# A change to a kernel

A Trainium2 kernel in raw Bass. Each change is traced through the code before it is run; then its result is given, and at the end why.

## The inputs

From the reference program:

~~~python
D_MODEL = 1024
BATCH = 1
SEQ = 512
DEPTH = 1
DEC_BATCH = 1
DEC_SEQ = 256
PAST_LEN = 128
HEAD_DIM = 64
N_HEADS_A = 8
N_HEADS_B = 8
N_KV_B = 2
WIDTH_A = N_HEADS_A * HEAD_DIM
WIDTH_B = N_HEADS_B * HEAD_DIM
KV_WIDTH_B = N_KV_B * HEAD_DIM
MIX_WIDTH = WIDTH_A + WIDTH_B
DILATED_PATTERNS = ((128, 1), (512, 4), (2048, 16))
GRID_W = 64
ROPE_THETA = 10000.0
Q_BLOCK = 128
LN_EPS = 1e-5
RMS_EPS = 1e-6
NEG_BIG = -1e30
DEEPNORM_ALPHA = (2.0 * DEPTH) ** 0.25
DEEPNORM_BETA = (8.0 * DEPTH) ** -0.25
IN_SIZES = (WIDTH_A, WIDTH_A, WIDTH_A, WIDTH_A, WIDTH_B, KV_WIDTH_B, KV_WIDTH_B, WIDTH_B)
IN_WIDTH = 4 * WIDTH_A + 2 * WIDTH_B + 2 * KV_WIDTH_B
IN_SPLITS = tuple(int(v) for v in np.cumsum(IN_SIZES)[:-1])
kernel_name = "hymba_dilated_gqa_axial_encoder"
_drawn_inputs = setup_inputs
def setup_inputs(seed: int = 0) -> dict:
    key = jax.random.key(seed)
    ks = jax.random.split(key, 8)
    x_prompt = jax.random.normal(ks[0], (BATCH, SEQ, D_MODEL), jnp.float32)
    x_sample = jax.random.normal(ks[1], (DEC_BATCH, DEC_SEQ, D_MODEL), jnp.float32)
    col_scale = np.concatenate([
        np.ones(WIDTH_A), np.ones(WIDTH_A), np.full(WIDTH_A, DEEPNORM_BETA), np.ones(WIDTH_A),
        np.ones(WIDTH_B), np.ones(KV_WIDTH_B), np.full(KV_WIDTH_B, DEEPNORM_BETA), np.ones(WIDTH_B),
    ]).astype(np.float32)
    w_in = jax.random.normal(ks[2], (DEPTH, D_MODEL, IN_WIDTH), jnp.float32) * (D_MODEL ** -0.5)
    w_in = w_in * jnp.asarray(col_scale)[None, None, :]
    w_out = jax.random.normal(ks[3], (DEPTH, MIX_WIDTH, D_MODEL), jnp.float32) * (MIX_WIDTH ** -0.5) * DEEPNORM_BETA
    q_norm = 1.0 + 0.02 * jax.random.normal(ks[4], (DEPTH, HEAD_DIM), jnp.float32)
    k_norm = 1.0 + 0.02 * jax.random.normal(ks[5], (DEPTH, HEAD_DIM), jnp.float32)
    ln_g = 1.0 + 0.02 * jax.random.normal(ks[6], (DEPTH, D_MODEL), jnp.float32)
    ln_b = 0.02 * jax.random.normal(ks[7], (DEPTH, D_MODEL), jnp.float32)
    return {"x_prompt": x_prompt, "x_sample": x_sample, "w_in": w_in, "w_out": w_out,
            "q_norm": q_norm, "k_norm": k_norm, "ln_g": ln_g, "ln_b": ln_b}
def setup_inputs(seed=0):
    import zlib
    import numpy as np
    out = dict(_drawn_inputs(seed))
    spreads = {}
    factors = {'q_norm': 27.684, 'k_norm': 22.899, 'ln_g': 7.48, 'ln_b': 7.843}
    for name, (base, spread) in spreads.items():
        noise = np.random.default_rng([zlib.crc32(name.encode()), seed]).standard_normal(out[name].shape)
        drawn = base * np.exp(spread * noise) if base else spread * noise
        out[name] = __import__('jax').numpy.asarray(drawn.astype(out[name].dtype))
    for name, factor in factors.items():
        out[name] = (out[name] * factor).astype(out[name].dtype)
    return out
~~~

## The kernel

This version passes the check below. Parts that the changes do not touch are left out, as marked.

~~~python
import math
from contextlib import ExitStack
import numpy as np
import concourse.bass as bass
from concourse import mybir
F32 = mybir.dt.float32
F32R = mybir.dt.float32r
ALU = mybir.AluOpType
ACT = mybir.ActivationFunctionType
AX = mybir.AxisListType
P = 128
D_MODEL = 1024
SEQ, DEC_SEQ = 512, 256
HEAD_DIM = 64
N_HEADS_A, N_HEADS_B, N_KV_B = 8, 8, 2
WIDTH_A, WIDTH_B, KV_WIDTH = N_HEADS_A * HEAD_DIM, N_HEADS_B * HEAD_DIM, N_KV_B * HEAD_DIM
DILATED_PATTERNS = ((128, 1), (512, 4), (2048, 16))
GRID_W = 64
ROPE_THETA = 10000.0
LN_EPS, RMS_EPS = 1e-5, 1e-6
ALPHA = 2.0 ** 0.25
SCALE = HEAD_DIM ** -0.5
NEG_BIG = -1e30
QT = SEQ // P
ST = DEC_SEQ // P
TILES = QT + ST
TOK = TILES * P
KT = D_MODEL // P
CW = 256
HPC = CW // HEAD_DIM
IN_WIDTH = 4 * WIDTH_A + 2 * WIDTH_B + 2 * KV_WIDTH
IN_CHUNKS, OUT_CHUNKS = IN_WIDTH // CW, D_MODEL // CW
COL = dict(qa=0, ka=WIDTH_A, va=2 * WIDTH_A, qb=3 * WIDTH_A, kb=3 * WIDTH_A + WIDTH_B,
           vb=3 * WIDTH_A + WIDTH_B + KV_WIDTH)
H_WIDTH = COL["vb"] + KV_WIDTH
CHUNKS = IN_CHUNKS + OUT_CHUNKS
ORDER = [10, 8, 11, 9, 12, 0, 2, 4, 6, 1, 3, 5, 7]
KEYS_B = 10
ALONE = 3
NORM, ROPE, VALUE, GATE = range(4)
KIND = {8: NORM, 9: NORM, 10: NORM, 11: GATE, 12: GATE, 0: ROPE, 1: ROPE, 2: ROPE, 3: ROPE,
        4: VALUE, 5: VALUE, 6: GATE, 7: GATE}
HOME = {10: COL["kb"], 8: COL["qb"], 9: COL["qb"] + CW, 11: 4, 12: 6, 0: 0, 1: CW, 2: 2 * CW, 3: 3 * CW,
        4: 4 * CW, 5: 5 * CW, 6: 0, 7: 2}
SLICES = KT // 2
RAW = 2
RING = 6
HEADS = N_HEADS_B + N_HEADS_A
UNITS = QT + 1
NU = HEADS * UNITS
GROUPS = QT // 2 + 1
PRING = 4
CONSTS_AFTER = 3
DVE_LOW_CHUNKS = (0, 1, 2, 3)
LAG = 3
STEPS = NU + LAG + 1
SPLIT_STEPS = (73, 75, 77, 79, 80, 81, 82)
OUT_IN_DRAIN = 4
BESIDE = ((0, 3), (5, 9), (55, 44), (62, 50), (65, 52), (72, 54))
MASK_W = (QT - 1) * P + SEQ
C_IDENT, C_MASK = 0, P
C_COSA = C_MASK + MASK_W
C_SINA = C_COSA + QT * HEAD_DIM
C_COSB = C_SINA + QT * HEAD_DIM
C_SINB = C_COSB + QT * HEAD_DIM
C_W = C_SINB + QT * HEAD_DIM
def shape_constants():
    c = np.zeros((P, C_W), np.float32)
    c[:, C_IDENT:C_IDENT + P] = np.eye(P, dtype=np.float32)
    dist = np.arange(P)[:, None] - np.arange(MASK_W)[None, :] + (QT - 1) * P
    count = sum(((dist % dil == 0) & (abs(dist) <= dil * (window // (2 * dil)))).astype(np.int64)
                for window, dil in DILATED_PATTERNS)
    c[:, C_MASK:C_MASK + MASK_W] = np.where(count > 0, np.log(np.maximum(count, 1)) / SCALE, NEG_BIG)
    def angles(pos, dim):
        inv = 1.0 / (np.float32(ROPE_THETA) ** (np.arange(0, dim, 2, dtype=np.float32) / np.float32(dim)))
        a = pos.astype(np.float32)[:, None] * inv.astype(np.float32)[None, :]
        a = np.concatenate([a, a], -1)
        sign = np.where(np.arange(dim) < dim // 2, -1.0, 1.0)
        return np.cos(a), np.sin(a) * sign
# ... lines 80 to 83 left out
    for at, table in ((C_COSA, cos_a), (C_SINA, sin_a), (C_COSB, cos_b), (C_SINB, sin_b)):
        c[:, at:at + QT * HEAD_DIM] = table.reshape(QT, P, HEAD_DIM).transpose(1, 0, 2).reshape(P, -1)
    return c
def head_columns(j):
    if j < N_HEADS_B:
        kv = j // (N_HEADS_B // N_KV_B)
        return (COL["qb"] + 64 * j, COL["kb"] + 64 * kv, COL["vb"] + 64 * kv,
                (WIDTH_A + 64 * j) // P, kv, False)
    h = j - N_HEADS_B
    return (COL["qa"] + 64 * h, COL["ka"] + 64 * h, COL["va"] + 64 * h, 64 * h // P, N_KV_B + h, True)
def head_rows(j):
    return slice(HEAD_DIM * (j % 2), HEAD_DIM * (j % 2 + 1))
def build(nc, x_prompt, x_sample, w_in, w_out, q_norm, k_norm, ln_g, ln_b, consts, y_prompt, y_sample):
    ctx = ExitStack()
    with ctx:
        def sb(name, shape, dt=F32):
            return ctx.enter_context(nc.sbuf_tensor(name, shape, dt))
        def sem(name):
            return ctx.enter_context(nc.semaphore(name))
        t_hi = sb("t_hi", [P, KT, TOK], F32R)
        t_lo = sb("t_lo", [P, KT, TOK], F32R)
        w_hi = sb("w_hi", [P, RING, 2, CW], F32R)
        w_lo = sb("w_lo", [P, RING, 2, CW], F32R)
# ... lines 107 to 115 left out
        raw = sb("raw", [P, RAW, 2, CW])
# ... lines 117 to 121 left out
        prob = sb("prob", [P, PRING, SEQ])
# ... lines 123 to 125 left out
        den = sb("den", [P, 2, TILES])
        norms = prob[:, 0, 0:2 * HEAD_DIM].rearrange("p (w d) -> p w d", w=2)
        ssq = sb("ssq", [P, 2, TILES, HPC])
        squares = tanh[:].rearrange("p (n c) -> p n c", c=CW)
# ... lines 130 to 136 left out
        stats = cst[:, C_COSB:C_COSB + TILES * OUT_CHUNKS * 6] \
            .rearrange("p (t c s) -> p t c s", c=OUT_CHUNKS, s=6)
        mv = cst[:, C_SINB:C_SINB + TILES * 2].rearrange("p (t s) -> p t s", s=2)
        lnr = cst[:, C_SINB + TILES * 2:C_SINB + TILES * 6].rearrange("p (t s) -> p t s", s=4)
        def table(at, t):
            k = t if t < QT else t - QT
            return cst[:, at + k * HEAD_DIM:at + (k + 1) * HEAD_DIM]
        bank = [ctx.enter_context(nc.psum_tensor(f"bank{i}", [P, 512], F32)) for i in range(8)]
        acc, s_ps, pt_ps, o_ps, t_ps = bank[0:2], bank[2:4], bank[4:6], bank[6], bank[7]
        x_loaded = [sem(f"x_loaded{t}") for t in range(TILES)]
        x_half_loaded, ident_loaded, consts_loaded = sem("x_half_loaded"), sem("ident_loaded"), sem("consts_loaded")
        norms_loaded = sem("norms_loaded")
        raw_loaded = [sem(f"raw_loaded{i}") for i in range(RAW)]
        hi_done = sem("w_hi_done")
        w_lo_pool, w_lo_dve = sem("w_lo_pool"), sem("w_lo_dve")
        tables_ready = sem("tables_ready")
        pool_consts = sem("pool_consts")
        xt_written, xt_hi, xt_lo = sem("xt_written"), sem("xt_hi"), sem("xt_lo")
        acc_ready = sem("acc_ready")
        act_evacuated, dve_evacuated = sem("act_evacuated"), sem("dve_evacuated")
        tanh_done = sem("tanh_done")
        products_ready, rope_added = sem("products_ready"), sem("rope_added")
        squared, summed, rstd_ready, normed = sem("squared"), sem("summed"), sem("rstd_ready"), sem("normed")
        pool_step, dve_step = sem("pool_step"), sem("dve_step")
        t_written, t_hi_done, t_lo_done = sem("t_written"), sem("t_hi_done"), sem("t_lo_done")
        v_split, keys_doubled = sem("v_split"), sem("keys_doubled")
        s_ready, s_masked = sem("s_ready"), sem("s_masked")
        exp_done = sem("exp_done")
        pt_ready, pt_hi_done, pt_lo_done = sem("pt_ready"), sem("pt_hi_done"), sem("pt_lo_done")
        pv_done, low_copied = sem("pv_done"), sem("low_copied")
        den_inverted, scaled, mixed = sem("den_inverted"), sem("scaled"), sem("mixed")
        mix_hi, mix_lo_pool, mix_lo_dve = sem("mix_hi"), sem("mix_lo_pool"), sem("mix_lo_dve")
        slice_used = sem("slice_used")
        xres_loaded = sem("xres_loaded")
        ln_loaded = sem("ln_loaded")
        stats_ready, ln_rstd, ln_normed, ln_scaled, y_ready = (
            sem("stats_ready"), sem("ln_rstd"), sem("ln_normed"), sem("ln_scaled"), sem("y_ready"))
        stored = sem("stored")
        block = ctx.enter_context(nc.Block())
        AHEAD = (IN_CHUNKS + 1) * SLICES + RAW
        def kind_of(c):
            return KIND[ORDER[c]] if c < IN_CHUNKS else None
        parts = [2 * (CW // P) if kind_of(c) == GATE else TILES for c in range(CHUNKS)]
        items = [(c, n) for c in range(CHUNKS) for n in range(parts[c])]
        index = {item: i for i, item in enumerate(items)}
        IN_ITEMS = index[(IN_CHUNKS, 0)]
        evac = []
        n_act = n_dve = n_rot = 0
        for c, n in items:
            n_rot += kind_of(c) in (NORM, ROPE)
            if kind_of(c) in (NORM, VALUE):
                n_act += 1
                evac.append((act_evacuated, n_act))
            elif kind_of(c) == ROPE:
                evac.append((products_ready, n_rot))
            else:
                n_dve += 1
                evac.append((dve_evacuated, n_dve))
        gates = [item for item in items if kind_of(item[0]) == GATE]
        ropes = [item for item in items if kind_of(item[0]) in (NORM, ROPE)]
        norm_chunks = [c for c in range(IN_CHUNKS) if kind_of(c) == NORM]
        beside = [item for item in items if ALONE <= item[0] < IN_CHUNKS]
        def items_before(u):
            for (u0, n0), (u1, n1) in zip(BESIDE, BESIDE[1:]):
                if u <= u1:
                    return n0 + (u - u0) * (n1 - n0) // (u1 - u0)
            return len(beside)
        def items_at(u):
            return beside[items_before(u):items_before(u + 1)]
        first_items = beside[:items_before(0)]
        assert BESIDE[-1][1] == len(beside)
        WIDE = 4
        def accumulator(i):
            return s_ps[i - IN_ITEMS - 2] if IN_ITEMS + 2 <= i < IN_ITEMS + WIDE else acc[i % 2]
        def last_in_bank(i):
            return {IN_ITEMS + WIDE: IN_ITEMS, IN_ITEMS + WIDE + 1: IN_ITEMS + 1}.get(i, i - 2)
        def chunk_end(list_, w_chunk):
            c = ORDER.index(w_chunk)
            return sum(1 for item in list_ if item[0] <= c)
        def copies_through(w_chunk):
            c = ORDER.index(w_chunk)
            return evac[index[(c, parts[c] - 1)]][1]
        def heads_chunk(j, what):
            if j < N_HEADS_B:
                return {"q": 8 + j // HPC, "k": KEYS_B, "v": KEYS_B}[what]
            return {"q": 0, "k": 2, "v": 4}[what] + (j - N_HEADS_B) // HPC
        def late_tiles(c, n):
            return range(n * TILES // parts[c], (n + 1) * TILES // parts[c])
        def slices_at(c, n):
            at = {1: [0], 3: [1], 5: [2, 3]} if parts[c] == TILES else {0: [0], 2: [1], 3: [2, 3]}
            return [(c + 1) * SLICES + s for s in at.get(n, [])]
        def on_dve(g):
            return g % 2 == 1 and (g // SLICES in DVE_LOW_CHUNKS)
        def low_taken(g):
            return (w_lo_dve if on_dve(g) else w_lo_pool), sum(1 for s in range(g + 1) if on_dve(s) == on_dve(g))
        def chunk_source(c):
            if c < IN_CHUNKS:
                w, at, order = w_in, ORDER[c] * CW, list(range(KT))
            else:
                w, at, order = w_out, (c - IN_CHUNKS) * CW, split_order
            return w[:, at:at + CW].rearrange("(k p) n -> p k n", p=P), order
        def x_rows(t):
            return x_prompt[t * P:(t + 1) * P, :] if t < QT else x_sample[(t - QT) * P:(t - QT + 1) * P, :]
        def y_rows(t):
            return y_prompt[t * P:(t + 1) * P, :] if t < QT else y_sample[(t - QT) * P:(t - QT + 1) * P, :]
        own_kv = [j == 0 or head_columns(j)[4] != head_columns(j - 1)[4] for j in range(HEADS)]
        def staging(j):
            return [("q", j)] + ([("k", j)] if own_kv[j] else []) + [("r", j)]
        steps = {u: [] for u in range(STEPS)}
        for j in range(HEADS - 1):
            for n, b in enumerate(staging(j + 1)):
                steps[UNITS * j + (0, 2, 3)[n]].append(b)
        first = staging(0)
        t_count = {}
        for b in first + [b for u in range(STEPS) for b in steps[u]]:
            t_count[b] = len(t_count)
        staged = [t_count[staging(j)[-1]] + 1 for j in range(HEADS)]
        split_order = [*range(N_HEADS_A // 2, KT), *range(N_HEADS_A // 2)]
        split_at = dict(zip(SPLIT_STEPS, split_order))
        def group_of(u):
            j, k = divmod(u, UNITS)
            return GROUPS * j + k // 2
        def groups_at(u):
            v = u - LAG - 1
            return [group_of(v)] if 0 <= v < NU and (v == NU - 1 or group_of(v + 1) != group_of(v)) else []
        def mixed_through(j):
            return GROUPS * (j + 1)
        def transposed_at(u):
            return group_of(u) % 2, u % UNITS % 2
        def norm_heads(c):
            return N_KV_B if ORDER[c] == KEYS_B else HPC
        @block.sync
        def _(sp):
            def load_slice(g):
                if g >= RAW:
                    sp.wait_ge(*low_taken(g - RAW))
                c, s = divmod(g, SLICES)
                source, order = chunk_source(c)
                k = order[2 * s]
                sp.dma_start(raw[:, g % RAW, :, :], source[:, k:k + 2, :]) \
                    .then_inc(raw_loaded[g % RAW], 16)
            sp.dma_start(h[:, 0, 0:D_MODEL // 2], x_rows(0)[:, 0:D_MODEL // 2]).then_inc(x_half_loaded, 16)
            sp.dma_start(h[:, 0, D_MODEL // 2:D_MODEL], x_rows(0)[:, D_MODEL // 2:D_MODEL]).then_inc(x_loaded[0], 16)
            for t in range(1, TILES):
                if t <= RAW:
                    load_slice(t - 1)
                sp.dma_start(h[:, t, 0:D_MODEL], x_rows(t)).then_inc(x_loaded[t], 16)
                if t == CONSTS_AFTER:
                    sp.dma_start(cst[:, P:C_W], consts[:, P:C_W]).then_inc(consts_loaded, 16)
            for g in range(RAW, AHEAD):
                load_slice(g)
            sp.wait_ge(t_written, staged[HEADS - 1])
            sp.wait_ge(v_split, HEADS // 2 + N_KV_B)
            for t in range(TILES):
                sp.dma_start(h[:, t, 0:D_MODEL], x_rows(t)).then_inc(xres_loaded, 16)
            for n, src in enumerate((ln_g, ln_b)):
                for k in range(2):
                    sp.dma_start(h[:, 2 * n + k, 2 * WIDTH_A:3 * WIDTH_A],
                                 src[None, k * 512:(k + 1) * 512].to_broadcast([P, 512])).then_inc(ln_loaded, 16)
            for g in range(AHEAD, CHUNKS * SLICES):
                load_slice(g)
            for t in range(TILES):
                for n in range(2):
                    sp.wait_ge(y_ready, 2 * t + n + 1)
                    cols = slice(n * 512, (n + 1) * 512)
                    sp.dma_start(y_rows(t)[:, cols], h[:, t, cols]).then_inc(stored, 16)
            sp.wait_ge(stored, 2 * 16 * TILES)
        @block.tensor
        def _(pe):
            def transpose_batch(dst, pieces):
                for n, src in enumerate(pieces):
                    ins = nc.tensor.transpose(dst[0:src.shape[-1], n * P:(n + 1) * P], src, ident)
                return ins
            def x_transposes(t):
                for b in range(2):
                    pe.wait_ge(x_half_loaded if t == b == 0 else x_loaded[t], 16)
                    i = 2 * t + b
                    if i >= 2:
                        pe.wait_ge(xt_lo, i - 1)
                    transpose_batch(pt_ps[i % 2], [h[:, t, (4 * b + n) * P:(4 * b + n + 1) * P] for n in range(4)]) \
                        .then_inc(xt_written, 1)
            def accumulate(c, n, m):
# ... lines 319 to 324 left out
                if n == 0 and m % 2 == 0:
                    pe.wait_ge(*low_taken(g))
                if c == IN_CHUNKS and n == 0:
                    if k >= N_HEADS_A // 2:
# ... lines 329 to 346 left out
                elif n == parts[c] - 1 and m % 2 == 1:
                    ins.then_inc(slice_used, 1)
            def project(c, n):
                for m in range(KT):
                    accumulate(c, n, m)
            def wide_tile(m):
                if m == 0:
                    pe.wait_ge(s_masked, NU)
                for n in range(WIDE):
                    accumulate(IN_CHUNKS, n, m)
            def t_batch(b):
                n = t_count[b]
                if n:
                    pe.wait_ge(t_lo_done, n)
                qc, kc, _, _, kv, _ = head_columns(b[1])
                if b[0] == "q":
                    pe.wait_ge(rope_added, chunk_end(ropes, heads_chunk(b[1], "q")))
                    pieces = [h[:, t, qc:qc + HEAD_DIM] for t in range(QT)]
                elif b[0] == "k":
                    pe.wait_ge(keys_doubled, kv + 1)
                    pieces = [k_two[:, t, :] for t in range(QT)]
                else:
                    pieces = [h[:, QT + t, qc:qc + HEAD_DIM] for t in range(ST)]
                    if own_kv[b[1]]:
                        pieces += [k_two[:, QT + t, :] for t in range(ST)]
                transpose_batch(t_ps, pieces).then_inc(t_written, 1)
# ... lines 373 to 392 left out
            def prob_transposes(u):
                pe.wait_ge(scaled, u + 1)
                if u >= 2:
                    pe.wait_ge(pt_lo_done, u - 1)
                transpose_batch(pt_ps[u % 2], [prob[:, u % PRING, n * P:(n + 1) * P] for n in range(4)]) \
                    .then_inc(pt_ready, 1)
# ... lines 399 to 417 left out
                    passes = [(o, v, hi), (o[0:HEAD_DIM], v[:, 0:HEAD_DIM], lo)]
                    last = n == keys - 1
                    for out, lhs, rhs in passes[::-1] if last else passes:
                        ins = nc.tensor.matmul(out, lhs, rhs, start=(n == 0 and rhs is hi), stop=(last and rhs is hi))
                ins.then_inc(pv_done, 1)
            pe.wait_ge(ident_loaded, 16)
            x_transposes(0)
            for t in range(TILES):
                if t + 1 < TILES:
                    x_transposes(t + 1)
                pe.wait_ge(xt_lo, 2 * t + 2)
                project(0, t)
            for c in range(1, ALONE):
                for n in range(parts[c]):
                    project(c, n)
            for b, item in zip(first, first_items):
                t_batch(b)
                project(*item)
            for u in range(STEPS):
                if u < NU:
                    scores(u)
                elif u < NU + OUT_IN_DRAIN:
                    wide_tile(u - NU)
                for b in steps[u]:
                    t_batch(b)
                if LAG <= u < NU + LAG:
                    prob_transposes(u - LAG)
                for g in groups_at(u):
                    values(g)
                for item in items_at(u):
                    project(*item)
            for m in range(OUT_IN_DRAIN, KT):
                wide_tile(m)
            for c in range(IN_CHUNKS, CHUNKS):
                for n in range(WIDE if c == IN_CHUNKS else 0, parts[c]):
                    project(c, n)
        def t_destination(b):
            j = b[1]
            kv = head_columns(j)[4]
            if b[0] == "q":
                return [(0, SEQ, q_st[0:HEAD_DIM, j % 2, 0:SEQ])]
            if b[0] == "k":
                return [(0, SEQ, k_hi[:, kv % 2, 0:SEQ])]
            out = [(0, DEC_SEQ, q_st[0:HEAD_DIM, j % 2, SEQ:TOK])]
            if own_kv[j]:
                out.append((DEC_SEQ, 2 * DEC_SEQ, k_hi[:, kv % 2, SEQ:TOK]))
            return out
        @block.scalar
        def _(act):
            act.dma_start(cst[:, 0:P], consts[:, 0:P]).then_inc(ident_loaded, 16)
            act.dma_start(norms[:, 0, :], q_norm[None, :].to_broadcast([P, HEAD_DIM])).then_inc(norms_loaded, 16)
            act.dma_start(norms[:, 1, :], k_norm[None, :].to_broadcast([P, HEAD_DIM])).then_inc(norms_loaded, 16)
            def weights_high(g):
                act.wait_ge(raw_loaded[g % RAW], 16 * (g // RAW + 1))
                if g >= RING:
                    c, s = divmod(g - RING, SLICES)
                    if s < SLICES - 1:
                        act.wait_ge(slice_used, (SLICES - 1) * c + s + 1)
                    else:
                        act.wait_ge(acc_ready, index[(c, parts[c] - 1)] + 1)
                nc.scalar.activation(w_hi[:, g % RING, :, :], raw[:, g % RAW, :, :], ACT.Copy).then_inc(hi_done, 1)
            def x_high(t):
                for b in range(2):
                    i = 2 * t + b
                    act.wait_ge(xt_written, i + 1)
                    nc.scalar.activation(t_hi[:, 4 * b:4 * b + 4, t * P:(t + 1) * P],
                                         pt_ps[i % 2][:].rearrange("p (n q) -> p n q", n=4), ACT.Copy) \
                        .then_inc(xt_hi, 1)
            def evacuate(c, n):
                i = index[(c, n)]
                kind = kind_of(c)
                if kind == ROPE:
                    return
                act.wait_ge(acc_ready, i + 1)
                if kind == GATE:
                    m = gates.index((c, n))
                    w = SEQ if n % 2 == 0 else DEC_SEQ
                    if m >= 1:
                        act.wait_ge(dve_evacuated, m)
                    if n == 0:
                        act.wait_ge(summed, TILES * sum(1 for d in norm_chunks if d < c))
                    nc.scalar.activation(tanh[:, 0:w], acc[i % 2][:, 0:w], ACT.Tanh, scale=0.5) \
                        .then_inc(tanh_done, 1)
                else:
                    at = HOME[ORDER[c]]
                    nc.scalar.activation(h[:, n, at:at + CW], acc[i % 2][:, 0:CW], ACT.Copy).then_inc(act_evacuated, 1)
            def t_high(b):
                n = t_count[b]
                act.wait_ge(t_written, n + 1)
                if b[0] in ("q", "k"):
                    j = b[1]
                    if j >= 2:
                        act.wait_ge(s_ready, UNITS * (j - 1))
                for a, z, dst in t_destination(b):
                    ins = nc.scalar.activation(dst, t_ps[0:dst.shape[0], a:z], ACT.Copy)
                ins.then_inc(t_hi_done, 1)
            def exps(u):
                j, k = divmod(u, UNITS)
                act.wait_ge(s_masked, u + 1)
                rows = [(k, 0, SEQ)] if k < QT else [(QT + t, t * DEC_SEQ, (t + 1) * DEC_SEQ) for t in range(ST)]
                for t, a, z in rows:
                    s = prob[:, u % PRING, a:z]
                    ins = nc.scalar.activation(s, s, ACT.Exp, scale=-1.0, bias=nmax[:, j % 2, t:t + 1],
                                               accum_out=den[:, j % 2, t:t + 1])
                ins.then_inc(exp_done, 1)
            def prob_high(u):
                act.wait_ge(pt_ready, u + 1)
                if group_of(u) >= 2:
                    act.wait_ge(pv_done, group_of(u) - 1)
                slot, place = transposed_at(u)
                nc.scalar.activation(p_hi[:, slot, place, :], pt_ps[u % 2][:], ACT.Copy).then_inc(pt_hi_done, 1)
            def copy_low(g):
                act.wait_ge(pv_done, g + 1)
                rows = head_rows(g // GROUPS)
                nc.scalar.activation(o_lo[rows, :], o_ps[HEAD_DIM:P, 0:2 * P], ACT.Copy).then_inc(low_copied, 1)
            def split_mixed(n):
                e = split_order[n]
                if n == 0:
                    act.wait_ge(acc_ready, IN_ITEMS)
                j = 2 * e - N_HEADS_A if e >= N_HEADS_A // 2 else 2 * e + N_HEADS_B
                act.wait_ge(mixed, mixed_through(j + 1))
                nc.scalar.activation(t_hi[:, e, :], mix_t[:, e, :], ACT.Copy).then_inc(mix_hi, 1)
            for g in range(2):
                weights_high(g)
            x_high(0)
            for g in range(2, 4):
                weights_high(g)
            for t in range(1, TILES):
                x_high(t)
                for g in slices_at(0, t):
                    weights_high(g)
                evacuate(0, t - 1)
            evacuate(0, TILES - 1)
            for c in range(1, ALONE):
                for n in range(parts[c]):
                    for g in slices_at(c, n):
                        weights_high(g)
                    evacuate(c, n)
            for b, (c, n) in zip(first, first_items):
                t_high(b)
                for g in slices_at(c, n):
                    weights_high(g)
                evacuate(c, n)
            for u in range(STEPS):
                for b in steps[u]:
                    t_high(b)
                if LAG <= u < NU + LAG:
                    prob_high(u - LAG)
                if u < NU:
                    exps(u)
                for g in groups_at(u):
                    copy_low(g)
                for c, n in items_at(u):
                    for g in slices_at(c, n):
                        weights_high(g)
                    evacuate(c, n)
                if u in split_at:
                    split_mixed(split_order.index(split_at[u]))
            split_mixed(KT - 1)
            for g in range((IN_CHUNKS + 1) * SLICES, CHUNKS * SLICES):
                weights_high(g)
            for t in range(TILES):
                act.wait_ge(ln_rstd, t + 1)
                r = h[:, t, 0:D_MODEL]
                nc.scalar.activation(r, r, ACT.Identity, scale=lnr[:, t, 0:1], bias=lnr[:, t, 1:2]) \
                    .then_inc(ln_normed, 1)
        @block.vector
        def _(dve):
            links = [0]
            def after(ins):
                links[0] += 1
                ins.then_inc(dve_step, 1)
                dve.wait_ge(dve_step, links[0])
# ... lines 591 to 600 left out
            def heads_of(ap):
                return ap.rearrange("p (m d) -> p m d", d=HEAD_DIM)
            def x_low(t):
                for b in range(2):
                    i = 2 * t + b
                    dve.wait_ge(xt_hi, i + 1)
                    at = t_hi[:, 4 * b:4 * b + 4, t * P:(t + 1) * P]
                    nc.vector.tensor_tensor(t_lo[:, 4 * b:4 * b + 4, t * P:(t + 1) * P],
                                            pt_ps[i % 2][:].rearrange("p (n q) -> p n q", n=4),
                                            at.bitcast(F32), ALU.subtract).then_inc(xt_lo, 1)
            def rotate(src, cos, sin, heads, block_w, n):
                if n >= 2:
                    dve.wait_ge(rope_added, n - 1)
                nc.vector.tensor_tensor(heads_of(tmp_c[:, n % 2, 0:heads * HEAD_DIM]), heads_of(src),
                                        cos[:, None, :].to_broadcast([P, heads, HEAD_DIM]), ALU.mult)
                ins = swap_halves(tmp_s[:, n % 2, 0:heads * HEAD_DIM], src, sin, heads, block_w)
                ins.then_inc(products_ready, 1)
            def sums(c, t):
                i = norm_chunks.index(c)
                n = i * TILES + t
                dve.wait_ge(squared, n + 1)
                m = norm_heads(c)
                nc.vector.reduce_sum(ssq[:, i % 2, t, 0:m], heads_of(squares[:, n % 2, 0:m * HEAD_DIM]), axis=AX.X) \
                    .then_inc(summed, 1)
            def norm_and_rotate(c, t):
                cos, sin = (cos_k, sin_k) if ORDER[c] == KEYS_B else (cos_b, sin_b)
                m = norm_heads(c)
                i = norm_chunks.index(c)
                dve.wait_ge(rstd_ready, i + 1)
                at = HOME[ORDER[c]]
                src = h[:, t, at:at + m * HEAD_DIM]
                k = t if t < QT else t - QT
                r = rstd[:, i % 2, t * HPC:t * HPC + m]
                after(nc.vector.tensor_tensor(heads_of(src), heads_of(src),
                                              r[:, :, None].to_broadcast([P, m, HEAD_DIM]), ALU.mult))
                rotate(src, cos[:, k, :], sin[:, k, :], m, HEAD_DIM // 2, ropes.index((c, t)))
            def evacuate(c, n):
                i = index[(c, n)]
                if kind_of(c) == GATE:
                    m = gates.index((c, n))
                    cols = slice(0, SEQ) if n % 2 == 0 else slice(SEQ, TOK)
                    w = cols.stop - cols.start
                    dve.wait_ge(tanh_done, m + 1)
                    nc.vector.scalar_tensor_tensor(
                        out=mix_t[:, HOME[ORDER[c]] + n // 2, cols], in0=tanh[:, 0:w], scalar=1.0,
                        in1=acc[i % 2][:, 0:w], op0=ALU.add, op1=ALU.mult).then_inc(dve_evacuated, 1)
                elif kind_of(c) == ROPE:
                    dve.wait_ge(acc_ready, i + 1)
                    rotate(acc[i % 2][:, 0:CW], table(C_COSA, n), table(C_SINA, n), HPC, HEAD_DIM,
                           ropes.index((c, n)))
# ... lines 651 to 667 left out
            def prob_low(u):
                dve.wait_ge(pt_hi_done, u + 1)
                slot, place = transposed_at(u)
                nc.vector.tensor_tensor(p_lo[:, slot, place, :], pt_ps[u % 2][:], p_hi[:, slot, place, :].bitcast(F32),
                                        ALU.subtract).then_inc(pt_lo_done, 1)
            def t_low(b):
                n = t_count[b]
                dve.wait_ge(t_hi_done, n + 1)
                for a, z, dst in t_destination(b):
                    if b[0] == "k" or a:
                        kv = head_columns(b[1])[4]
                        lo = k_lo[:, kv % 2, 0:SEQ] if b[0] == "k" else k_lo[:, kv % 2, SEQ:TOK]
                        ins = nc.vector.tensor_tensor(lo, t_ps[:, a:z], dst.bitcast(F32), ALU.subtract)
                    else:
                        low = q_st[HEAD_DIM:P, b[1] % 2, 0:SEQ] if b[0] == "q" else \
                            q_st[HEAD_DIM:P, b[1] % 2, SEQ:TOK]
                        ins = nc.vector.tensor_tensor(low, t_ps[0:HEAD_DIM, a:z], dst.bitcast(F32), ALU.subtract)
                ins.then_inc(t_lo_done, 1)
            def invert(u):
                j, k = divmod(u, UNITS)
                t = slice(k, k + 1) if k < QT else slice(QT, TILES)
                dve.wait_ge(exp_done, u + 1)
                nc.vector.reciprocal(den[:, j % 2, t], den[:, j % 2, t]).then_inc(den_inverted, 1)
            def mix(g):
                j, k = divmod(g, GROUPS)
                rows = head_rows(j)
                dve.wait_ge(low_copied, g + 1)
                o = o_lo[rows, :]
                after(nc.vector.tensor_tensor(o, o_ps[0:HEAD_DIM, 0:2 * P], o, ALU.add))
                gate = mix_t[rows, head_columns(j)[3], 2 * P * k:2 * P * (k + 1)]
                nc.vector.tensor_tensor(gate, o, gate, ALU.mult).then_inc(mixed, 1)
            def weights_low(g):
                if on_dve(g):
                    dve.wait_ge(hi_done, g + 1)
                    nc.vector.tensor_tensor(w_lo[:, g % RING, :, :], raw[:, g % RAW, :, :],
                                            w_hi[:, g % RING, :, :].bitcast(F32), ALU.subtract).then_inc(w_lo_dve, 1)
            def mixed_low(n):
                e = split_order[n]
                dve.wait_ge(mix_hi, n + 1)
                nc.vector.tensor_tensor(t_lo[:, e, :], mix_t[:, e, :], t_hi[:, e, :].bitcast(F32), ALU.subtract) \
                    .then_inc(mix_lo_dve, 1)
            nc.vector.memset(zero[:], 0.0)
            nc.vector.memset(half[:], -0.5).then_inc(pool_consts, 1)
            x_low(0)
            for g in range(SLICES):
                weights_low(g)
            dve.wait_ge(consts_loaded, 16)
            dve.wait_ge(norms_loaded, 32)
            for w, cos, sin in ((1, cos_k[:], sin_k[:]), (0, cos_b, sin_b)):
                g = norms[:, w, :]
                nc.vector.tensor_tensor(cos, cos_b, g[:, None, :].to_broadcast([P, QT, HEAD_DIM]), ALU.mult)
                q = HEAD_DIM // 4
                for k in range(4):
                    o = k ^ 1
                    nc.vector.tensor_tensor(sin[:, :, k * q:(k + 1) * q], sin_b[:, :, k * q:(k + 1) * q],
                                            g[:, None, o * q:(o + 1) * q].to_broadcast([P, QT, q]), ALU.mult) \
                        .then_inc(tables_ready, 1)
                dve.wait_ge(tables_ready, 4 if w else 8)
            for t in range(1, TILES):
                x_low(t)
                for g in slices_at(0, t):
                    weights_low(g)
                sums(0, t - 1)
            sums(0, TILES - 1)
            def after_projection(c, n):
                for g in slices_at(c, n):
                    weights_low(g)
                if kind_of(c) == NORM:
                    sums(c, n)
                if kind_of(c - 1) == NORM:
                    for t in late_tiles(c, n):
                        norm_and_rotate(c - 1, t)
                evacuate(c, n)
            for c in range(1, ALONE):
                for n in range(parts[c]):
                    after_projection(c, n)
            for b, item in zip(first, first_items):
                t_low(b)
                after_projection(*item)
            for u in range(STEPS):
                if 1 <= u < NU + 1:
                    invert(u - 1)
                if u < NU:
                    mask_max(u)
                for b in steps[u]:
                    t_low(b)
                if LAG <= u < NU + LAG:
                    prob_low(u - LAG)
                for g in groups_at(u):
                    mix(g)
                for item in items_at(u):
                    after_projection(*item)
                if split_at.get(u, KT) < N_HEADS_A // 2:
                    mixed_low(split_order.index(split_at[u]))
            mixed_low(KT - 1)
            def residual(c, t):
                i = index[(IN_CHUNKS + c, t)]
                r = h[:, t, c * CW:(c + 1) * CW]
                dve.wait_ge(acc_ready, i + 1)
                after(nc.vector.scalar_tensor_tensor(out=r, in0=r, scalar=ALPHA, in1=accumulator(i)[:, 0:CW],
                                                     op0=ALU.mult, op1=ALU.add))
                nc.vector.bn_stats(stats[:, t, c, :], r).then_inc(dve_evacuated, 1)
                if c == OUT_CHUNKS - 1:
                    dve.wait_ge(*evac[i])
                    nc.vector.bn_aggr(mv[:, t, :], stats[:, t, :, :]).then_inc(stats_ready, 1)
            def affine(t):
                dve.wait_ge(ln_normed, t + 1)
                r = h[:, t, 0:512]
                after(nc.vector.tensor_tensor(r, r, h[:, 0, 2 * WIDTH_A:3 * WIDTH_A], ALU.mult))
                nc.vector.tensor_tensor(r, r, h[:, 2, 2 * WIDTH_A:3 * WIDTH_A], ALU.add).then_inc(y_ready, 1)
                dve.wait_ge(ln_scaled, t + 1)
                r = h[:, t, 512:D_MODEL]
                nc.vector.tensor_tensor(r, r, h[:, 3, 2 * WIDTH_A:3 * WIDTH_A], ALU.add).then_inc(y_ready, 1)
            dve.wait_ge(xres_loaded, 16 * TILES)
            dve.wait_ge(ln_loaded, 64)
# ... lines 783 to 787 left out
            for t in range(TILES - 2, TILES):
                affine(t)
        @block.gpsimd
        def _(pool):
            links = [0]
            def after(ins):
                links[0] += 1
                ins.then_inc(pool_step, 1)
                pool.wait_ge(pool_step, links[0])
            def inverse_root(out, v, y, power):
                after(nc.gpsimd.tensor_tensor(y, v, power, ALU.pow))
                return newton(out, v, y)
            def newton(out, v, y):
                after(nc.gpsimd.tensor_tensor(out, y, y, ALU.mult))
                after(nc.gpsimd.tensor_tensor(out, out, v, ALU.mult))
                after(nc.gpsimd.tensor_scalar(out, out, -0.5, 1.5, ALU.mult, ALU.add))
                return nc.gpsimd.tensor_tensor(out, out, y, ALU.mult)
            def weights_low(g):
                if on_dve(g):
                    return
                pool.wait_ge(hi_done, g + 1)
                nc.gpsimd.tensor_tensor(w_lo[:, g % RING, :, :], raw[:, g % RAW, :, :],
                                        w_hi[:, g % RING, :, :].bitcast(F32), ALU.subtract).then_inc(w_lo_pool, 1)
            def square(c, t):
                n = norm_chunks.index(c) * TILES + t
                m = norm_heads(c)
                pool.wait_ge(*evac[index[(c, t)]])
                if t == 0:
                    before = sum(1 for g in gates if g[0] < c)
                    if before:
                        pool.wait_ge(dve_evacuated, before)
                if n >= 2:
                    pool.wait_ge(summed, n - 1)
                at = HOME[ORDER[c]]
                src = h[:, t, at:at + m * HEAD_DIM]
                nc.gpsimd.tensor_tensor(squares[:, n % 2, 0:m * HEAD_DIM], src, src, ALU.mult).then_inc(squared, 1)
            def head_views(c, t):
                i, m = norm_chunks.index(c), norm_heads(c)
                flat = slice(t * HPC, t * HPC + m)
                return ssq[:, i % 2, t, 0:m], rstd[:, i % 2, flat], scr[:, flat], half[:, 0:m]
            def head_power(c, t):
                i = norm_chunks.index(c)
                pool.wait_ge(summed, i * TILES + t + 1)
                v, _, y, power = head_views(c, t)
                after(nc.gpsimd.tensor_scalar(v, v, 1.0 / HEAD_DIM, RMS_EPS, ALU.mult, ALU.add))
                after(nc.gpsimd.tensor_tensor(y, v, power, ALU.pow))
            def head_rstd(c):
                i, m = norm_chunks.index(c), norm_heads(c)
                if i >= 2:
                    pool.wait_ge(products_ready, (i - 1) * TILES)
                out, y = (a.rearrange("p (t m) -> p t m", m=HPC)[:, :, 0:m] for a in (rstd[:, i % 2, :], scr[:]))
                newton(out, ssq[:, i % 2, :, 0:m], y).then_inc(rstd_ready, 1)
            def add_rotation(c, t):
                n = ropes.index((c, t))
                m = norm_heads(c)
                pool.wait_ge(products_ready, n + 1)
                if ORDER[c] in (0, 1, 2, 3):
                    pool.wait_ge(xt_written, 2 * TILES)
                at = HOME[ORDER[c]]
                nc.gpsimd.tensor_tensor(h[:, t, at:at + m * HEAD_DIM], tmp_c[:, n % 2, 0:m * HEAD_DIM],
                                        tmp_s[:, n % 2, 0:m * HEAD_DIM], ALU.add).then_inc(rope_added, 1)
# ... lines 849 to 859 left out
            def double_keys(j):
                kc, kv, is_a = head_columns(j)[1], *head_columns(j)[4:6]
                pool.wait_ge(rope_added, chunk_end(ropes, heads_chunk(j, "k")))
                if kv:
                    before = max(i for i in range(j) if own_kv[i])
                    pool.wait_ge(t_written, t_count[("r", before)] + 1)
                out = k_two[:].rearrange("p t (n d) -> p t n d", n=2)
                nc.gpsimd.tensor_scalar(out, h[:, :, None, kc:kc + HEAD_DIM].to_broadcast([P, TILES, 2, HEAD_DIM]),
                                        1.0, 0.0, ALU.mult, ALU.add).then_inc(keys_doubled, 1)
            def scale(u):
                j, k = divmod(u, UNITS)
                pool.wait_ge(den_inverted, u + 1)
                rows = [(k, 0, SEQ)] if k < QT else [(QT + t, t * DEC_SEQ, (t + 1) * DEC_SEQ) for t in range(ST)]
                for t, a, z in rows:
                    s = prob[:, u % PRING, a:z]
                    ins = nc.gpsimd.tensor_scalar(s, s, den[:, j % 2, t:t + 1], 0.5, ALU.mult, ALU.mult)
                ins.then_inc(scaled, 1)
            def mixed_low(n):
                e = split_order[n]
                pool.wait_ge(mix_hi, n + 1)
                nc.gpsimd.tensor_tensor(t_lo[:, e, :], mix_t[:, e, :], t_hi[:, e, :].bitcast(F32), ALU.subtract) \
                    .then_inc(mix_lo_pool, 1)
# ... lines 882 to 884 left out
            for t in range(TILES):
                for g in slices_at(0, t):
                    weights_low(g)
                square(0, t)
# ... lines 889 to 891 left out
            head_rstd(0)
            def beside_projection(c, n):
                for g in slices_at(c, n):
                    weights_low(g)
                if kind_of(c) == NORM:
                    square(c, n)
                    if n:
                        head_power(c, n - 1)
                if kind_of(c - 1) == NORM:
                    for t in late_tiles(c, n):
                        add_rotation(c - 1, t)
                if kind_of(c) == NORM and n == TILES - 1:
                    head_power(c, n)
                    head_rstd(c)
                if kind_of(c) == ROPE:
                    add_rotation(c, n)
            for c in range(1, ALONE):
                for n in range(parts[c]):
                    beside_projection(c, n)
            double_keys(0)
            for item in first_items:
                beside_projection(*item)
            split_values(0)
            for u in range(STEPS):
                j, k = divmod(u, UNITS)
                if 1 <= u < NU + 1:
                    scale(u - 1)
                for item in items_at(u):
                    beside_projection(*item)
                if j + 1 < HEADS and own_kv[j + 1] and k == 0:
                    double_keys(j + 1)
                if 0 < j < HEADS and own_kv[j] and k == 2:
                    split_values(j)
                if split_at.get(u, 0) >= N_HEADS_A // 2:
                    mixed_low(split_order.index(split_at[u]))
            for g in range((IN_CHUNKS + 1) * SLICES, CHUNKS * SLICES):
                weights_low(g)
            def scale_second_half(t):
                pool.wait_ge(ln_normed, t + 1)
                r = h[:, t, 512:D_MODEL]
                nc.gpsimd.tensor_tensor(r, r, h[:, 1, 2 * WIDTH_A:3 * WIDTH_A], ALU.mult).then_inc(ln_scaled, 1)
            pool.wait_ge(ln_loaded, 64)
            for t in range(TILES):
# ... lines 935 to 944 left out
def kernel(**inputs):
# ... lines 946 to 959 left out
    args = [nc.dram_tensor(n, a.shape, F32, kind="ExternalInput").ap() for n, a in arrays.items()]
    args += [nc.dram_tensor(n, (s, D_MODEL), F32, kind="ExternalOutput").ap()
# ... lines 962 to 966 left out
~~~

## The check

Each version is built for the chip and then run in the instruction-level simulator with its race detector on. The run must end, and the outputs must be finite and agree with the reference within bounds. A version can fail by a data race, a semaphore race, a deadlock, NaN or inf, wrong values, a read of memory that it has not written, or a refusal by the build. The simulator fills memory that was never written with NaN and refuses most reads of bytes that still belong to an earlier tile.

## Change 1, to the kernel above

~~~diff
--- before.py
+++ after.py
@@ -50,13 +50,13 @@
 NU = HEADS * UNITS
 GROUPS = QT // 2 + 1
 PRING = 4
-CONSTS_AFTER = 3
+CONSTS_AFTER = 1
 DVE_LOW_CHUNKS = (0, 1, 2, 3)
 LAG = 3
 STEPS = NU + LAG + 1
 SPLIT_STEPS = (73, 75, 77, 79, 80, 81, 82)
 OUT_IN_DRAIN = 4
-BESIDE = ((0, 3), (5, 9), (55, 44), (62, 50), (65, 52), (72, 54))
+BESIDE = ((0, 5), (5, 11), (55, 44), (62, 50), (65, 52), (72, 54))
 MASK_W = (QT - 1) * P + SEQ
 C_IDENT, C_MASK = 0, P
 C_COSA = C_MASK + MASK_W
~~~

### Trace

1. Hunks, in order.
   - `CONSTS_AFTER` 3 to 1: the `cst[:, P:C_W]` DMA with `consts_loaded` moves earlier on the sync queue.
   - `BESIDE`: the first points become (0, 5), (5, 11). This alters `items_before`, `items_at` and `first_items` on PE, ACT, DVE and Pool, and so `acc_ready`, `act_evacuated`, `hi_done`, `slice_used`, `raw` and `w_hi`/`w_lo`.

2. `CONSTS_AFTER`. The sync loop runs t=1: `load_slice(0)`, x tile 1, now the constants; then t=2: `load_slice(1)`, x tile 2, and so on. Could the move put a DMA behind a wait that needs it? `if g >= RAW` guards the only wait, and g is 0 or 1 here, so nothing blocks. `dve.wait_ge(consts_loaded, 16)` has a single producer, and the Trainium skill's DMA page says the full 16 means that all data has landed. Columns 0:P are loaded separately by ACT, so the two destinations are disjoint. This hunk is closed.

3. Schedule arithmetic. `ALONE = 3`, and chunk 3 is `ORDER[3]` = 9, kind NORM, with 6 parts. So `beside` starts (3,0), (3,1), ..., (3,5), (4,0). `items_before(0)` = 5 + 0 = 5, so `first_items = beside[:5]` = (3,0) to (3,4). `items_before(1)` = 5 + 6//5 = 6, so `items_at(0)` = [(3,5)]. `items_before(2)` = 5 + 12//5 = 7, so `items_at(1)` = [(4,0)]. The last point stays (72, 54), so the assert on `BESIDE[-1][1]` is unaffected.

4. Who runs the five first items? `first = staging(0)` is [("q",0), ("k",0), ("r",0)], since `own_kv[0]` is true: length 3. PE has `for b, item in zip(first, first_items)`, and ACT and DVE use the same zip. A zip stops at the shorter list, so these three engines run (3,0), (3,1), (3,2) only. Pool has `for item in first_items: beside_projection(*item)` and runs all five. Items (3,3) and (3,4) are projected by nobody: `items_at` starts from 5. Before the change the lists had equal length, 3 and 3.

5. Pool at (3,3). `slices_at(3,3)` gives g = 4*4+1 = 17. `on_dve(17)`: 17//4 = 4 is not in `DVE_LOW_CHUNKS`, so Pool waits `hi_done >= 18`. ACT has by then converted slices 0 to 16 (16 at item (3,1)), which is 17 increments. ACT never calls `weights_high(17)`.

6. Could another increment release Pool? ACT at u=0 reaches (3,5), whose slices are 18 and 19. `weights_high(18)` needs `slice_used >= 3*3+0+1` = 10, which PE posts during part n=5 of chunk 3. If PE gets there, slice 18's activation makes `hi_done` 18, and Pool would take slice 17, which ACT never converted. Whether PE first waits for the bank's earlier evacuation is in the partly left-out `accumulate`; both cases are followed below.

7. Case PE waits on `evac[last_in_bank(21)]`. Index of (3,5) is 6+6+4+5 = 21, so the item is 19 = (3,3), with `act_evacuated >= 16`. ACT has 12 from chunks 0 and 1 plus 3, so 15. ACT is at `weights_high(18)` waiting for `slice_used` from PE. PE waits for ACT, ACT for PE, and Pool for `hi_done`: a hang.

8. Case PE does not wait. Slice 18 is converted, then Pool does slice 17 and goes on to `square(3,3)`: `pool.wait_ge(*evac[index[(c, t)]])` needs `act_evacuated >= 16`. ACT may convert slice 19, then `evacuate(3,5)` needs `acc_ready >= 22`. The running count of projected items is 6+6+4+3 = 19, and (3,5) makes it 20. PE needs two more items. Item (4,0) hits `pe.wait_ge(*low_taken(g))` for slices 16 to 19 at n=0; slices 18 and 19 are even/odd in chunk 4, both Pool's, and are issued at (3,5), behind the blocked `square(3,3)`. PE therefore stops within (4,0), the count stays below 22, ACT never posts 16, and Pool never moves. The cycle closes again.

9. DVE follows: at (3,5), `sums` waits `squared >= 18`, while Pool has posted 15. It cannot free anything above. `split_values(0)` stands behind `first_items` on Pool as well, so value preparation never starts.

10. Weighing. The constants move is harmless. The zip truncation drops two projections on three engines while Pool and the index-based counts still expect them. The read of the unconverted slice 17 is possible only on one reading of an unseen wait; the hang follows on both. The forecast is that the run stops with PE, ACT and Pool waiting on one another around u=0 or u=1.

Verdict before the run: it deadlocks (chance of passing: 2 in 100).

### Result

The version deadlocked.

~~~text
DeadlockException: Deadlock detected!
simulate(): machine quiescent with 47 timeline(s) still parked — deadlock:
  core 0 I-4230: parked on SemWait { wait: SyncWait { sync_type: semaphore, id: 151, ant_name: Some("slice_used"), wait_mode: sem_ge_imm, wait_value: Some(10), wait_reg: None }, receive_overhead_ns: 8 }
  core 0 I-5300: parked on SemWait { wait: SyncWait { sync_type: semaphore, id: 126, ant_name: Some("squared"), wait_mode: sem_ge_imm, wait_value: Some(18), wait_reg: None }, receive_overhead_ns: 7 }
  core 0 I-6676: parked on SemWait { wait: SyncWait { sync_type: semaphore, id: 112, ant_name: Some("w_hi_done"), wait_mode: sem_ge_imm, wait_value: Some(18), wait_reg: None }, receive_overhead_ns: 35 }
  core 0 I-825: parked on SemWait { wait: SyncWait { sync_type: semaphore, id: 121, ant_name: Some("act_evacuated"), wait_mode: sem_ge_imm, wait_value: Some(16), wait_reg: None }, receive_overhead_ns: 29 }
[cut]
~~~

## Trying a fix

Steps 4, 5 and 7 found it: `w_hi_done` 18 is Pool at (3,3), `slice_used` 10 is ACT before slice 18, `squared` 18 is DVE at (3,5), `act_evacuated` 16 is likely PE. The message is cut. PE, ACT and DVE each need the items beyond `first`.

~~~diff
--- before.py
+++ after.py
@@ -434,4 +434,6 @@
                 t_batch(b)
                 project(*item)
+            for item in first_items[len(first):]:
+                project(*item)
             for u in range(STEPS):
                 if u < NU:
@@ -556,4 +558,8 @@
             for b, (c, n) in zip(first, first_items):
                 t_high(b)
+                for g in slices_at(c, n):
+                    weights_high(g)
+                evacuate(c, n)
+            for c, n in first_items[len(first):]:
                 for g in slices_at(c, n):
                     weights_high(g)
@@ -744,4 +750,6 @@
             for b, item in zip(first, first_items):
                 t_low(b)
+                after_projection(*item)
+            for item in first_items[len(first):]:
                 after_projection(*item)
             for u in range(STEPS):
~~~

All four engines now run (3,3) and (3,4) before u=0, so slice 17 is converted, `act_evacuated` reaches 16 and the counts match `index` again. No item comes later than under the old `BESIDE`, so keys and values are still ready for their heads. Both columns and banks keep their waits. The remaining risk is a left-out wait in `accumulate` or `scores` that assumes the old placement of items, which looks small. Chance of passing: 90 in 100.

The patched version passed the check.

The run confirms that walking the rest of `first_items` on PE, ACT and DVE ends the deadlock, with no second fault behind it; the patched version was not run on a chip. This cures the fault, adds no wait beyond those that the two items carry themselves, and keeps both hunks of the change. The two extra items run after the pairs, beside no transpose batch. The three `zip` calls would still drop batches if `first_items` were shorter than `first`. That the `act_evacuated` wait is PE's rests on a left-out line, as "likely" says.

## Why change 1 failed

The deciding rule, from the code and the message, is that a wait for at least a count hangs when the increments it still needs can come only from instructions that were never issued or that stand behind this wait or another that never passes. The Trainium skill's page on debugging hangs lists unsatisfiable semaphore waits as a cause, so a chip would hang too (not run). Before the change `items_before(0)` was 3, equal to `len(staging(0))`, and nothing in the printed code asserts that equality.

The trace in hindsight. Step 4 decided it and holds. Steps 6 to 8 stood on the left-out lines of `accumulate` and followed both readings. The result bears out step 7: Pool, ACT and DVE account for the other three waits, which leaves `act_evacuated` to PE. Step 8's branch was not met, and the read of the unconverted slice 17 of step 6 did not occur, since `w_hi_done` never reached 18.

The patched version lacks that second fault, because ACT now converts slice 17 at (3,3), before slice 18. It also keeps `CONSTS_AFTER = 1` and passes, which agrees with step 2's closure of the constants move.

To carry over. When a schedule constant changes the length of a list that several engines walk, check every loop over it: a `zip` with a list of fixed length drops the surplus silently on some engines, while others still wait for those items.
